# A change to a kernel

A Trainium2 kernel in raw Bass. Each change is traced through the code before it is run; then its result is given, and at the end why.

## The inputs

From the reference program:

~~~python
D_MODEL = 1024
BATCH = 1
SEQ = 256
DEPTH = 2
N_EVEN = (DEPTH + 1) // 2
N_ODD = DEPTH // 2
EPS = 1e-6
ROPE_THETA = 10000.0
Q_BLOCK = 128
GDN_HEADS = 4
GDN_DK = 128
GDN_DV = 128
GDN_CONV = 4
GDN_CHUNK = 64
GDN_QK = GDN_HEADS * GDN_DK
GDN_V = GDN_HEADS * GDN_DV
GDN_CONV_CH = 2 * GDN_QK + GDN_V
MOBA_HEADS = 4
MOBA_DH = 128
MOBA_BLOCK = 256
MOBA_TOPK = 3
MOBA_W = MOBA_HEADS * MOBA_DH
HY_SIZES = (GDN_CONV_CH, GDN_V, GDN_HEADS, GDN_HEADS, MOBA_W, MOBA_W, MOBA_W)
HY_IN = sum(HY_SIZES)
HY_SPLITS = tuple(int(i) for i in np.cumsum(HY_SIZES)[:-1])
HY_OUT = GDN_V + MOBA_W
MLA_HEADS = 8
MLA_Q_RANK = 512
MLA_KV_RANK = 256
MLA_NOPE = 128
MLA_ROPE = 64
MLA_V = 128
MLA_IN = MLA_Q_RANK + MLA_KV_RANK + MLA_ROPE
PEER_HEADS = 8
PEER_NKEYS = 128
PEER_EXPERTS = PEER_NKEYS * PEER_NKEYS
PEER_DKEY = 256
PEER_TOPK = 16
PEER_TOK_CHUNK = 128
GRID_W = 64
CTX_LEN = 256
N_EVEN_2 = (DEPTH + 1) // 2
N_ODD_2 = DEPTH // 2
H_A = 4
DK_A = 128
DV_A = 128
H_B = 4
DK_B = 64
def setup_inputs(seed=0):
    out = dict(first_inputs(seed))
    for name, value in second_inputs(seed + 1).items():
        if name != "x":
            out[name + "_2"] = value
    return out
def setup_inputs(seed=0):
    import zlib
    import numpy as np
    out = dict(_drawn_inputs(seed))
    spreads = {}
    factors = {'norm_mix': 6.027,
     'norm_ffn': 4.104,
     'gdn_o_norm': 8.0,
     'mla_q_norm': 8.0,
     'mla_kv_norm': 8.0,
     'norm_g_2': 2.801,
     'hgrn_lb_2': 5.147,
     'ab_out_g_2': 8.0,
     'attn_qk_g_2': 8.0}
    for name, (base, spread) in spreads.items():
        noise = np.random.default_rng([zlib.crc32(name.encode()), seed]).standard_normal(out[name].shape)
        drawn = base * np.exp(spread * noise) if base else spread * noise
        out[name] = jnp.asarray(drawn.astype(out[name].dtype))
    for name, factor in factors.items():
        out[name] = (out[name] * factor).astype(out[name].dtype)
    return out
~~~

## The kernel

This version passes the check below. Parts that the changes do not touch are left out, as marked.

~~~python
from contextlib import ExitStack, contextmanager
import numpy as np
import concourse.bass as bass
from concourse import mybir
F32 = mybir.dt.float32
F32R = mybir.dt.float32r
U32 = mybir.dt.uint32
I32 = mybir.dt.int32
ALU = mybir.AluOpType
ACT = mybir.ActivationFunctionType
AX_X = mybir.AxisListType.X
P = 128
# ... lines 13 to 15 left out
TC = 256
TA = T + TC
TT = T // P
LAT = slice(TC, TA)
# ... lines 20 to 29 left out
PH = 8
TOPK = 16
FF = 2816
FT = FF // P
# ... lines 34 to 45 left out
        self.sem = ctx.enter_context(nc.semaphore(name))
        self.n = 0
    def up(self, by=1):
        self.n += by
        return self.n
class Space:
    def __init__(self, tensor, size):
        self.tensor, self.size, self.at = tensor, size, 0
    def take(self, *shape, dt=None):
        n = int(np.prod(shape))
        assert self.at + n <= self.size, (self.at, n, self.size)
# ... lines 57 to 67 left out
class Norm:
    def __init__(self, core, source, work, root, warm=False):
        self.core, self.source, self.work, self.root, self.spare = core, source, work, root, work[:, KT - 1, :]
        self.n, self.warm, self.hosted, self.counted = source.shape[2], warm, 0, False
# ... lines 72 to 109 left out
    def tensor_norm(self, pe):
# ... lines 111 to 114 left out
        if self.hosted:
            if self.own:
                pe.wait_ge(c.padded.sem, self.padded0 + 1)
            c.aside_products(pe, 0, 8)
# ... lines 119 to 125 left out
        if self.hosted > 1:
            c.aside_products(pe, 8, 16)
# ... lines 128 to 131 left out
class Entry(Norm):
    def __init__(self, core, cols, gain, parts, work, hi, lo, room, keep=False, keys=None, counted=False):
# ... lines 134 to 137 left out
        self.hosted = 0
        self.counted = counted
    def host(self, jobs, own=None):
        c = self.core
        c.begin_aside(jobs, (7, 4))
        self.hosted, self.own, self.padded0 = len(jobs), own is not None, c.padded.n
        if self.own:
            c.row, c.pad = own
        c.n_used += 4 * self.hosted
        c.products_at += 8 * self.hosted
    def sync_begin(self, sp):
        c = self.core
        for j in range(self.hosted):
            c.fetch_group(sp, j)
        for j in range(self.hosted):
            c.store_row(sp, j)
    def sync_end(self, sp):
        c = self.core
        if self.hosted and self.own:
            sp.wait_ge(c.row_stored.sem, c.stored0 + sum(16 * job[3] for job in c.jobs))
    def finish(self):
# ... lines 159 to 164 left out
        if self.hosted:
            c.row_moved.up(self.hosted), c.row_stored.up(sum(16 * job[3] for job in c.jobs))
# ... lines 167 to 213 left out
                x = c.xT[:, k, self.cols.start + a:self.cols.start + b]
                ins = v.scalar_tensor_tensor(self.work[:, k, a:b], x, self.col[:, j * KT + k:j * KT + k + 1],
                                             ps[:, 6, a:b], ALU.mult, ALU.mult)
            ins.then_inc(c.entry_scaled.sem, 1)
            if k:
                low(k - 1)
        low(KT - 1)
    def tensor_tile(self, pe, k):
        pe.wait_ge(self.core.entry_low.sem, self.at[self.core.entry_low] + k + 1)
class GatedExit:
    def __init__(self, core, o, gates, gain, room, high, low, rows_of):
        self.core, self.o, self.gain, self.high, self.low, self.rows_of, self.hosted = core, o, gain, high, low, rows_of, 0
        M = 2 * HEADS
        self.squares, self.rows, self.pick = room.take(M, TA), room.take(TA)[0:M, :], room.take(M, P)[0:M]
        self.selector = room.take(2 * M - 1)
        self.gate = lambda m: gates[m // HEADS][:, m % HEADS, :]
        self.banks = (4, 5, 6, 7, 1, 2)
        self.bank = lambda m: self.banks[m % len(self.banks)]
        self.ready = core.b
        self.at = {x: x.n for x in (self.ready, core.squared, core.summed, core.inverted, core.rooted, core.widened,
# ... lines 234 to 241 stand in the diff
        c, M = self.core, 2 * HEADS
        if self.hosted:
            c.row_moved.up(self.hosted), c.row_stored.up(sum(16 * job[3] for job in c.jobs))
            c.close_aside()
        self.ready.up(), c.squared.up(M), c.summed.up(), c.inverted.up(), c.rooted.up(), c.widened.up(M)
        c.normalised.up(M), c.entry_high.up(M), c.entry_low.up(M)
    def sync_begin(self, sp):
        name, n_c, m0, m1, bank = self.rows_of[1:]
        self.core.rows_load(sp, name, n_c, m0, m1)
        for j in range(self.hosted):
            self.core.fetch_group(sp, j)
        for j in range(self.hosted):
            self.core.store_row(sp, j)
    def sync_end(self, sp):
        pass
    def scalar_begin(self, act):
        c = self.core
        for m in range(2 * HEADS):
            c.nc.scalar.activation(self.squares[:, m, :], self.o[:, m, :], ACT.Square).then_inc(c.squared.sem, 1)
    def scalar_root(self, act):
# ... lines 262 to 275 left out
        for m in range(M):
            v.scalar_tensor_tensor(self.gate(m), self.o[:, m, :], self.gain[:, m:m + 1], self.gate(m), ALU.mult, ALU.mult)
    def vector_root(self, dve):
        c, v, M = self.core, self.core.nc.vector, 2 * HEADS
        dve.wait_ge(c.summed.sem, self.at[c.summed] + 1)
        v.tensor_scalar(self.rows, c.ps[0:M, 0, :], 1.0 / P, EPS, ALU.mult, ALU.add).then_inc(c.dve_done.sem, 1)
        dve.wait_ge(c.dve_done.sem, c.dve_done.up())
        v.reciprocal(self.rows, self.rows).then_inc(c.inverted.sem, 1)
        out, name, n_c, m0, m1, bank = self.rows_of
        c.rows_add(dve, out, n_c, m0, m1, bank)
    def vector_parts(self, dve):
        c, v = self.core, self.core.nc.vector
        def low(m):
            dve.wait_ge(c.entry_high.sem, self.at[c.entry_high] + m + 1)
            v.tensor_tensor(self.low(m), self.o[:, m, :], self.high(m).bitcast(F32), ALU.subtract).then_inc(c.entry_low.sem, 1)
        for m in range(2 * HEADS):
            dve.wait_ge(c.widened.sem, self.at[c.widened] + m + 1)
            v.tensor_tensor(self.o[:, m, :], self.gate(m), c.ps[:, self.bank(m), :], ALU.mult).then_inc(c.normalised.sem, 1)
            if m:
                low(m - 1)
        low(2 * HEADS - 1)
# ... lines 297 to 304 stand in the diff
            ins = mm(c.ps[0:M, 0, :], self.selector[:, M - 1 - m:2 * M - 1 - m], self.squares[:, m, :],
# ... lines 306 to 313 stand in the diff
                pe.wait_ge(c.normalised.sem, self.at[c.normalised] + m + 1 - len(self.banks))
            mm(c.ps[:, self.bank(m), :], self.pick[:, m, :], self.rows, start=True, stop=True).then_inc(c.widened.sem, 1)
    def tensor_tile(self, pe, k):
        pe.wait_ge(self.core.entry_low.sem, self.at[self.core.entry_low] + k + 1)
class Core:
    def __init__(self, nc, ctx, dram, order):
        self.nc, self.dram = nc, dram
        sb = lambda name, n: ctx.enter_context(nc.sbuf_tensor(name, [P, n], F32))
        self.ring = sb("ring", RING * UNIT)
        self.small = Space(sb("small", 1496), 1496)
        self.xT = sb("x_sb", KT * TA)[:, :].rearrange("p (k t) -> p k t", k=KT)
        self.hsplit = ctx.enter_context(nc.sbuf_tensor("h_split", [P, 2, KT, T], F32R))
        self.ps = ctx.enter_context(nc.psum_tensor("ps", [P, 8, 512], F32))
        sig = lambda name: Signal(nc, ctx, name)
        self.arrived = [sig(f"slot{i}_arrived") for i in range(RING)]
        self.unit_used = sig("unit_used")
        self.tile_done = sig("tile_done")
        self.bank_free = sig("bank_free")
        self.pair_free = [sig("even_bank_free"), sig("odd_bank_free")]
        self.loaded, self.cond_loaded = sig("small_loaded"), sig("condition_loaded")
        self.padded = sig("condition_padded")
# ... lines 335 to 350 left out
        self.row_moved = sig("mod_row_moved")
        self.row_stored = sig("mod_row_stored")
        self.rows_back, self.rows_turned = sig("mod_rows_back"), sig("mod_rows_turned")
        self.jobs, self.products_at, self.to_keep = [], 0, []
# ... lines 355 to 359 left out
        self.n_loaded = self.n_used = 0
    def open_work(self, name, arena, slots, extra=1696):
# ... lines 362 to 369 left out
        if slots:
            self.split = self.work.enter_context(self.nc.sbuf_tensor(f"projection_split_{name}", [P, slots, 2, UNIT], F32R))
# ... lines 372 to 382 left out
    def stream(self, sp, n_units):
        end = min(self.n_used + n_units + RING, len(self.order))
# ... lines 385 to 406 left out
    def fetch(self, sp, u):
        if u >= len(self.order):
            return
        assert u == self.n_loaded
# ... lines 411 to 416 left out
    def project(self, n_m, kt, tile, takes, out_of="scalar"):
        units = n_m * kt // TPU
        assert n_m * kt % TPU == 0
        loops = n_m // 8 if kt == TPU and n_m >= 16 else 0
        pair = out_of == "pair"
        u0, t0 = self.n_used, self.tile_done.n
        free = self.pair_free if pair else [self.bank_free] * 2
        f0 = [x.n for x in free]
        ends = [(s + 1) * kt % TPU == 0 for s in range(n_m)]
# ... lines 426 to 479 left out
        self.n_used += units
# ... lines 481 to 494 left out
    def linear_tokens(self, n_m, kt, h, tiles, out):
        nc = self.nc
        assert TPU % kt == 0
# ... lines 498 to 512 left out
    def project_parts(self, split, n_m, kt, moving, takes_act, takes_dve=None, then_dve=None, entry=None,
# ... lines 514 to 516 left out
        assert n_m * kt % TPU == 0
        turns = (units - 1) // 8 if kt == TPU and units > 16 else 0
        u0 = self.n_used
# ... lines 520 to 526 left out
        assert add_up is None or not turns
# ... lines 528 to 545 left out
        with self.block() as block:
# ... lines 547 to 554 left out
            def _(act):
                def step(s, i):
                    if entry and i is None and s == 0:
                        entry.scalar_begin(act)
                        if entry.hosted:
                            entry.scalar_root(act)
                            self.keep_row(act, 0)
# ... lines 562 to 565 left out
                    if entry and i is None and s == 0:
# ... lines 567 to 569 left out
                        for j in range(1, entry.hosted):
                            self.keep_row(act, j)
# ... lines 572 to 635 left out
        self.n_used += units
# ... lines 637 to 645 left out
    def linear_normed(self, split, n_m, kt, moving, y, parts, gain, room, entry=None, ready=0):
        nc, v = self.nc, self.nc.vector
        c0, n = parts[0][0].start, moving(0, 0).shape[-1]
        total, squares, col = room.take(n), room.take(2, n), room.take(len(parts), KT)
# ... lines 650 to 661 left out
        def add_up(dve, m, evicted):
# ... lines 663 to 668 left out
            if m == 0:
                ins = v.tensor_copy(total, squares[:, 0, :])
            else:
                dve.wait_ge(added.sem, added0 + m)
                ins = v.tensor_tensor(total, total, squares[:, m % 2, :], ALU.add)
            ins.then_inc(added.sem, 1)
        self.project_parts(split, n_m, kt, moving, take, entry=entry, ready=ready, add_up=add_up)
        scales_made.up(), added.up(n_m)
        return total
    def add_streamed(self, y, parts, total, counted=True, jobs=None):
        nc, v, mm, ps = self.nc, self.nc.vector, self.nc.tensor.matmul, self.ps
        mark = self.arena.at
        c0, c1 = parts[0][0].start, parts[-1][0].stop
        n = c1 - c0
        nt = n // P
        diagonal, root, squares = self.arena.take(n), self.arena.take(nt), self.arena.take(KT, n)
        x = self.xT[:, :, c0:c1]
        scaled, summed, folded = self.a, self.c, self.e
        counts, inverted, rooted, diagonals, widened = (self.entry_counted, self.inverted, self.rooted, self.diagonals,
                                                        self.widened)
        QUARTERS = 4
        per = KT // QUARTERS
# ... lines 691 to 697 stand in the diff
                for t in range(nt):
                    ins = mm(ps[:, 5, t:t + 1], total[:, t * P:(t + 1) * P], self.ones[:, 0:1], start=True, stop=True)
                ins.then_inc(counts.sem, 1)
                if jobs:
                    self.aside_products(pe, 0, 8)
                else:
# ... lines 704 to 713 stand in the diff
                    for t in range(nt):
                        ins = mm(ps[:, 5, 16 + t:17 + t], squares[:, 0, t * P:(t + 1) * P], self.ones[:, 0:1],
                                 start=True, stop=True)
                    ins.then_inc(counts.sem, 1)
            @block.vector
            def _(dve):
                dve.wait_ge(counts.sem, at[counts] + 1)
                v.tensor_scalar(root, ps[:, 5, 0:nt], 1.0 / D, EPS, ALU.mult, ALU.add).then_inc(self.dve_done.sem, 1)
                dve.wait_ge(self.dve_done.sem, self.dve_done.up())
                v.reciprocal(root, root).then_inc(inverted.sem, 1)
                dve.wait_ge(rooted.sem, at[rooted] + 1)
                for t in range(nt):
                    ins = v.tensor_scalar(diagonal[:, t * P:(t + 1) * P], self.ident, root[:, t:t + 1], None, ALU.mult)
                ins.then_inc(diagonals.sem, 1)
                dve.wait_ge(widened.sem, at[widened] + 1)
                rooted_rows = ps[:, 6, 0:n].unsqueeze(1).broadcast_to([P, per, n])
                part = lambda i: slice(i * per, (i + 1) * per)
                fold = (lambda i: (squares[:, part(0), :], squares[:, part(i), :])) if counted else None
                for i in range(QUARTERS + 1):
                    if i < QUARTERS:
# ... lines 734 to 739 left out
                        dve.wait_ge(self.squared.sem, at[self.squared] + i - 1)
                        if i > 3:
                            dve.wait_ge(folded.sem, at[folded] + i - 3)
                        a, b = fold(i - 2)
                        v.tensor_tensor(a, a, b, ALU.add).then_inc(folded.sem, 1)
                if counted:
                    dve.wait_ge(self.squared.sem, at[self.squared] + QUARTERS)
                    dve.wait_ge(folded.sem, at[folded] + QUARTERS - 2)
                    a, b = fold(QUARTERS - 1)
                    v.tensor_tensor(a, a, b, ALU.add).then_inc(folded.sem, 1)
                    dve.wait_ge(folded.sem, at[folded] + QUARTERS - 1)
                    v.tensor_tensor(squares[:, 0, :], squares[:, 0, :], squares[:, 1, :], ALU.add).then_inc(folded.sem, 1)
            @block.scalar
            def _(act):
                act.wait_ge(inverted.sem, at[inverted] + 1)
                nc.scalar.activation(root, root, ACT.Sqrt).then_inc(rooted.sem, 1)
                if jobs:
                    self.keep_row(act, 0)
                if counted:
                    for i in range(QUARTERS):
# ... lines 760 to 774 stand in the diff
        scaled.up(QUARTERS), summed.up(QUARTERS), counts.up()
        if counted:
            self.squared.up(QUARTERS), folded.up(QUARTERS)
        self.arena.at = mark
    def column_sums(self, blocks, n, accumulate, bank=4):
        nc = self.nc
        with self.block() as block:
            @block.tensor
            def _(pe):
                for j, x in enumerate(blocks):
                    dst = self.ps[:, bank, 0:n] if accumulate else self.ps[:, bank + j, 0:n]
                    nc.tensor.matmul(dst, self.ones, x, start=(j == 0 or not accumulate),
                                     stop=(j == len(blocks) - 1 or not accumulate))
    def inverse_root(self, out, sums, scale, eps=EPS):
        nc = self.nc
        a = self.a
        with self.block() as block:
            @block.vector
            def _(dve):
                nc.vector.tensor_scalar(out, sums, scale, eps, ALU.mult, ALU.add).then_inc(self.dve_done.sem, 1)
                dve.wait_ge(self.dve_done.sem, self.dve_done.up())
# ... lines 796 to 863 left out
    def begin_aside(self, jobs, banks):
        assert not self.jobs
        self.jobs, self.aside_banks, self.products_at, self.aside_unit = jobs, banks, 0, self.n_used
        self.moved0, self.stored0 = self.row_moved.n, self.row_stored.n
    def aside_limit(self, n):
        first = self.products_at
        return first, min(first + n, 8 * len(self.jobs), first // 8 * 8 + 8 * len(self.aside_banks))
    def aside_products(self, pe, first, last):
        banks, unit0, moved0 = self.aside_banks, self.aside_unit, self.moved0
        for i in range(first, last):
            name, g, c0, n_c = self.jobs[i // 8]
            k, u = i % 8, unit0 + i // 2
            if i % 2 == 0 or i == first:
                self.await_unit(pe, u)
            if k < 4 and (k == 0 or i == first) and i // 8 >= len(banks):
                pe.wait_ge(self.row_moved.sem, moved0 + i // 8 + 1 - len(banks))
            q = k % 4 * 32
            ins = self.nc.tensor.matmul(self.ps[q:q + 32, banks[i // 8 % len(banks)], :], self.pad[:, k, c0, :],
                                        self.slot(u)[:, i % 2 * 512:i % 2 * 512 + 512], start=(k < 4), stop=(k >= 4))
            if i % 2:
                ins.then_inc(self.unit_used.sem, 1)
    def aside_counted(self, block, first, last):
# ... lines 886 to 890 left out
        self.n_used += len(units)
        self.products_at = last
        self.to_keep += [j for j in range(first // 8, last // 8)]
    def aside(self, block, n, cross=False):
# ... lines 895 to 898 left out
        def _(pe):
            self.aside_products(pe, first, last)
# ... lines 901 to 905 left out
    def keep_row(self, act, j):
        name, g, c0, n_c = self.jobs[j]
        act.wait_ge(self.unit_used.sem, self.aside_unit + 4 * (j + 1))
        if self.stored0 + j:
            act.wait_ge(self.row_stored.sem, self.stored0 + 16 * n_c * j)
        self.nc.scalar.activation(self.row, self.ps[:, self.aside_banks[j % len(self.aside_banks)], :], ACT.Copy
                                  ).then_inc(self.row_moved.sem, 1)
    def store_row(self, sp, j):
        name, g, c0, n_c = self.jobs[j]
        sp.wait_ge(self.row_moved.sem, self.moved0 + j + 1)
        for c in range(n_c):
            sp.dma_start(self.dram[f"rows_{name}"][g // 4, :, c, g % 4 * 4:g % 4 * 4 + 4, :].rearrange("q m p -> q (m p)"),
                         self.row[c:P:32, :]).then_inc(self.row_stored.sem, 16)
    def fetch_group(self, sp, j):
        for u in range(self.aside_unit + 4 * j, self.aside_unit + 4 * (j + 1)):
            self.fetch(sp, u + RING)
    def groups_hosted(self, first, n):
        kept = [j for j in range(first, first + n - 1)]
        self.row_moved.up(n - 1), self.row_stored.up(sum(16 * self.jobs[j][3] for j in kept))
        self.n_used += 4 * n
        self.products_at += 8 * n
        self.to_keep = [first + n - 1]
    def keep_rows(self, block):
        groups, self.to_keep = self.to_keep, []
        @block.scalar
        def _(act):
            for j in groups:
                self.keep_row(act, j)
        @block.sync
        def _(sp):
            for j in groups:
                self.store_row(sp, j)
        self.row_moved.up(len(groups)), self.row_stored.up(sum(16 * self.jobs[j][3] for j in groups))
    def end_aside(self):
        with self.block() as block:
            self.aside(block, 8 * len(self.jobs), True)
            @block.sync
            def _(sp):
                sp.wait_ge(self.row_stored.sem, self.row_stored.n)
        assert self.products_at == 8 * len(self.jobs) and not self.to_keep
        self.jobs = []
    def close_aside(self):
        assert self.products_at == 8 * len(self.jobs) and not self.to_keep
        self.jobs = []
# ... lines 950 to 952 left out
    def rows_load(self, sp, name, n_c, m0, m1, bias=None, stored=None):
        sp.wait_ge(self.row_stored.sem, self.row_stored.n if stored is None else stored)
# ... lines 955 to 1054 left out
    def attention(self, heads, n_keys, scale, scores, value, causal, hosted=0, rows=None, first_out=0, inner=None):
# ... lines 1056 to 1061 left out
        start = [sum(T - first[j] for j in range(k)) for k in range(nk + 1)]
        DEPTH = 3
        prob = [self.arena.take(TT, n_keys) for _ in range(DEPTH)]
        turned = [self.arena.take(nk * T) for _ in range(2)]
        top, total = [self.arena.take(TT) for _ in range(DEPTH)], [self.arena.take(TT) for _ in range(DEPTH)]
# ... lines 1067 to 1077 left out
        hosted0 = self.products_at
        out = lambda g, part: self.hsplit[:, part, first_out + g, :]
        u0, split = self.n_used + hosted // 2, self.split
        with self.block() as block:
            @block.tensor
            def _(pe):
                for h in range(heads + 3):
# ... lines 1085 to 1090 left out
                    if hosted and 1 <= h <= heads:
                        self.aside_products(pe, hosted0 + (h - 1) * hosted // heads, hosted0 + h * hosted // heads)
# ... lines 1093 to 1114 left out
            def _(dve):
                for h in range(heads + 4):
# ... lines 1117 to 1138 left out
                    if 1 <= h <= heads:
                        g = h - 1
                        dve.wait_ge(weighed.sem, base[weighed] + g + 1)
                        v.reciprocal(total[g % DEPTH], total[g % DEPTH]).then_inc(self.dve_done.sem, 1)
                        dve.wait_ge(self.dve_done.sem, self.dve_done.up())
                        for qt in range(TT):
                            p = prob[g % DEPTH][:, qt, 0:seen[qt]]
                            ins = v.tensor_scalar(p, p, total[g % DEPTH][:, qt:qt + 1], None, ALU.mult)
# ... lines 1147 to 1161 left out
            def _(act):
                for h in range(heads + 3):
                    if hosted > 8 and h == heads // 2 + 2:
                        self.keep_row(act, hosted0 // 8)
# ... lines 1166 to 1172 left out
                    if h < heads:
# ... lines 1174 to 1176 left out
                        for qt in range(TT):
                            ins = s.activation(prob[h % DEPTH][:, qt, 0:seen[qt]], score(h, qt), ACT.Exp,
                                               bias=top[h % DEPTH][:, qt:qt + 1],
                                               scale=scale if rows is None else rows[:, 0, h * TT + qt:h * TT + qt + 1],
                                               accum_out=total[h % DEPTH][:, qt:qt + 1])
# ... lines 1182 to 1191 left out
            if hosted:
                groups = range(hosted0 // 8, (hosted0 + hosted) // 8)
                @block.sync
                def _(sp):
                    for j in groups:
                        self.fetch_group(sp, j)
                        if j != groups[-1]:
                            self.store_row(sp, j)
# ... lines 1200 to 1311 left out
    def hybrid_inputs(self, c, r):
# ... lines 1313 to 1337 left out
        u0, f0, hi0, mul0 = self.n_used, free.n, hi_done.n, mul_done.n
# ... lines 1339 to 1341 left out
        up = lambda x: x.n + 1
        convolve_at = [5 + m * 3 // 2 for m in range(2 * HEADS)]
        decays_at = [8, 11, 14, 15]
        with self.block() as block:
# ... lines 1346 to 1354 left out
            def _(pe):
# ... lines 1356 to 1376 left out
                for t in range(TT):
                    for k in range(KT):
                        ins = nc.tensor.matmul(ps[:, 4, t * 8:(t + 1) * 8], self.hT[:, k, TC + t * P:TC + (t + 1) * P],
                                               c["gates"][:, k, :], start=(k == 0), stop=(k == KT - 1))
# ... lines 1381 to 1577 left out
        self.n_used += N_M + N_V
        free.n += N_M + N_V
    def hybrid(self, c):
# ... lines 1581 to 1600 left out
        self.begin_aside([("mod_0", g, 0, 1) for g in range(4, 12)] + [("mod_1", g, 0, 1) for g in range(10)], (7, 6))
# ... lines 1602 to 1632 left out
        group0 = self.products_at // 8
        assert self.products_at % 8 == 0
# ... lines 1635 to 1639 left out
        with self.block() as block:
            @block.tensor
            def _(pe):
                for n in range(rounds):
# ... lines 1644 to 1648 left out
                    self.aside_products(pe, 8 * (group0 + n), 8 * (group0 + n) + 4)
# ... lines 1650 to 1654 left out
                    self.aside_products(pe, 8 * (group0 + n) + 4, 8 * (group0 + n) + 8)
# ... lines 1656 to 1665 left out
            def _(act):
                for n in range(rounds):
# ... lines 1668 to 1670 left out
                    if n:
                        self.keep_row(act, group0 + n - 1)
            @block.sync
            def _(sp):
                for n in range(rounds):
                    self.fetch_group(sp, group0 + n)
                    if n:
                        self.store_row(sp, group0 + n - 1)
# ... lines 1679 to 1713 left out
        group0 = self.products_at // 8
        assert self.products_at % 8 == 0
        with self.block() as block:
            @block.tensor
            def _(pe):
                for n in range(chunks):
# ... lines 1720 to 1727 left out
                    self.aside_products(pe, 8 * (group0 + n), 8 * (group0 + n) + 4)
# ... lines 1729 to 1740 left out
                    self.aside_products(pe, 8 * (group0 + n) + 4, 8 * (group0 + n) + 8)
# ... lines 1742 to 1765 left out
            def _(act):
                for n in range(1, chunks):
                    self.keep_row(act, group0 + n - 1)
            @block.sync
            def _(sp):
                for n in range(chunks):
                    self.fetch_group(sp, group0 + n)
                    if n:
                        self.store_row(sp, group0 + n - 1)
# ... lines 1775 to 1786 left out
        with self.block() as block:
# ... lines 1788 to 1791 left out
            def _(sp):
                self.rows_load(sp, "mod_0", 1, 16, 48, None, self.stored0 + 16 * 8)
# ... lines 1794 to 1825 left out
    def peer(self, name, subkeys, gate_col, gain, scale, shift, hosted=()):
# ... lines 1827 to 1830 left out
        split = work.enter_context(nc.sbuf_tensor(f"split_{name}", [P, SPLITS, 2, UNIT], F32R))
# ... lines 1832 to 1841 left out
        if hosted:
            entry.host(hosted, (A.take(512), A.take(KT, 64).rearrange("p k (j c) -> p k j c", j=2)))
# ... lines 1844 to 1853 left out
        mx, total = A.take(PH), A.take(PH)
# ... lines 1855 to 1868 left out
        unit0 = self.n_used
# ... lines 1870 to 1877 left out
        with self.block() as block:
            @block.vector
            def _(dve):
# ... lines 1881 to 1949 left out
                for i, t in enumerate(HALVES):
# ... lines 1951 to 1984 left out
                    v.tensor_reduce(total, gate, AX_X, ALU.add).then_inc(done.sem, 1)
                    after()
                    v.reciprocal(total, total).then_inc(done.sem, 1)
                    after()
                    v.tensor_tensor(gate, gate, hw(total), ALU.mult).then_inc(found.sem, 1)
# ... lines 1990 to 2111 left out
        self.n_used += KEYS
# ... lines 2113 to 2116 left out
        unit0 = self.n_used
# ... lines 2118 to 2186 left out
        self.n_used += KEYS
# ... lines 2188 to 2213 left out
    def latent_inputs(self, c, entry, low, q, kn, vt):
# ... lines 2215 to 2224 left out
        u0, f0, t0 = self.n_used, free.n, self.tile_done.n
# ... lines 2226 to 2239 left out
        with self.block() as block:
# ... lines 2241 to 2315 left out
            def _(act):
# ... lines 2317 to 2336 left out
                self.keep_row(act, 0)
# ... lines 2338 to 2417 left out
        self.n_used += N_U
        free.n += N_L + len(tiles)
        A.at = mark
    def latent_attention(self, c, gain, scale, shift):
# ... lines 2422 to 2429 left out
        entry.host([("ada_0", 1, 1, 2)])
        self.latent_inputs(c, entry, low, q, kn, vt)
        self.begin_aside([("ada_0", 2, 1, 2)], (7,))
# ... lines 2433 to 2489 left out
    def swiglu(self, name, parts, gain_in, gain_out, counted, follow, hosted=()):
# ... lines 2491 to 2494 left out
        hidden = outer.enter_context(nc.sbuf_tensor(f"hidden_{name}", [P, 2, FT, n], F32R))
        slots = 2 if n > T else 4
        split = outer.enter_context(nc.sbuf_tensor(f"split_{name}", [P, slots, 2, UNIT], F32R))
        inner = ExitStack()
        h_parts = inner.enter_context(nc.sbuf_tensor(f"h_parts_{name}", [P, 2, KT, n], F32R))
        room = inner.enter_context(nc.sbuf_tensor(f"entry_{name}", [P, len(parts) * KT + n // P], F32))
# ... lines 2501 to 2505 left out
        if hosted:
            pad = work[:, 0, :].rearrange("p (k j c) -> p k j c", k=KT, j=2)
            entry.host(hosted, (flat(self.selT[:, 0:2, :]), pad))
# ... lines 2509 to 2535 left out
        room = inner.enter_context(nc.sbuf_tensor(f"room_{name}", [P, size], F32))
        self.arena = Space(room, size)
        y = inner.enter_context(nc.sbuf_tensor(f"y_{name}", [P, KT, n], F32))
        gates = [(c, g) for c, _, _, g in parts]
        total = self.linear_normed(split, KT, FT, lambda part, k: hidden[:, part, k, :], y, gates, gain_out, self.arena)
        self.add_streamed(y, gates, total, follow)
        inner.close()
        outer.close()
    def hgrn_heads(self, q, k, logf, value, resets, masks, out):
# ... lines 2545 to 2560 left out
        for n in range(len(items) + 2):
# ... lines 2562 to 2578 left out
            with self.block() as block:
# ... lines 2580 to 2631 left out
                if back:
                    at0, at1 = self.aside_limit(8)
                    @block.tensor
                    def _(pe):
# ... lines 2636 to 2648 left out
                        self.aside_products(pe, at0, min(at0 + 4, at1))
# ... lines 2650 to 2655 left out
                        for c in range(1, NC):
# ... lines 2657 to 2660 left out
                            if c == NC // 2:
                                self.aside_products(pe, min(at0 + 4, at1), at1)
# ... lines 2663 to 2679 left out
    def values_and_gates(self, c, r, proj, logf, resets, vt, pick, halves):
# ... lines 2681 to 2695 left out
        u0, f0 = self.n_used, free.n
        up = lambda x: x.n + 1
        with self.block() as block:
# ... lines 2699 to 2702 left out
            def _(pe):
                for k in range(KT):
                    ins = nc.tensor.matmul(ps[:, 4, :], c["gates"][:, k, :], self.hT[:, k, :],
# ... lines 2706 to 2833 left out
        self.n_used += M
        free.n += M
    def mlstm(self, c, r, qk, v_tok, out, pick, halves):
# ... lines 2837 to 2855 left out
        hosted0 = self.products_at // 8
        with self.block() as block:
            @block.tensor
            def _(pe):
# ... lines 2860 to 2898 left out
                for h in range(HEADS):
# ... lines 2900 to 2903 left out
                    self.aside_products(pe, 8 * (hosted0 + h), 8 * (hosted0 + h) + 8)
# ... lines 2905 to 2957 left out
            def _(act):
# ... lines 2959 to 2971 left out
                for h in range(HEADS):
# ... lines 2973 to 2975 left out
                    if h + 1 < HEADS:
                        self.keep_row(act, hosted0 + h)
# ... lines 2978 to 2980 left out
            def _(sp):
                for h in range(HEADS):
                    self.fetch_group(sp, hosted0 + h)
                    if h + 1 < HEADS:
                        self.store_row(sp, hosted0 + h)
# ... lines 2986 to 2989 left out
    def recurrent(self, c, gains, mods):
# ... lines 2991 to 2997 left out
        with ExitStack() as parts:
            h_parts = parts.enter_context(nc.sbuf_tensor("h_parts_recurrent", [P, 2, KT, TA], F32R))
            split = parts.enter_context(nc.sbuf_tensor("split_recurrent_in", [P, 2, 2, UNIT], F32R))
            room = parts.enter_context(nc.sbuf_tensor("entry_recurrent", [P, 2 * KT + 4], F32))
            entry = Entry(self, everything, gains[0], [(0, TC, mods[1][1], mods[0][1], True), (TC, TA, mods[1][0], mods[0][0], True)],
                          self.hT, lambda k: h_parts[:, 0, k, :], lambda k: h_parts[:, 1, k, :], room, keep=True)
            entry.host([("ada_0", g, 1, 2) for g in range(4, 6)])
# ... lines 3005 to 3011 left out
        pick = rest_room.enter_context(nc.sbuf_tensor("row_choice", [P, 2 * HEADS, P], F32R))
        halves = rest_room.enter_context(nc.sbuf_tensor("row_halves", [P, TA], F32R))[:, :]
        mark_room = A.at
        logf, resets = A.take(8, TA), [self.hT[:, 6 + d, :] for d in range(2)]
        inner = A.at
        r = self.mlstm_room()
        self.values_and_gates(c, r, proj, logf, resets, vt, pick, halves)
        self.begin_aside([("ada_0", g, 1, 2) for g in range(6, 12)] + [("ada_1", g, 1, 2) for g in range(8)], (7,))
        self.mlstm(c, r, qk, vt[:, :, HEADS * P:], lambda h: o[:, HEADS + h, :], pick, halves)
        A.at = inner
        self.hgrn_heads(lambda h: q[:, h, :], lambda h, d: z[:, d * HEADS + h, :],
                        lambda h, d: logf[:, d * HEADS + h, :], vt, resets, c["chunk_mask"], lambda h: o[:, h, :])
        self.end_aside()
        rest_room.close()
        A = self.arena = outer_arena
        with ExitStack() as parts:
            o_parts = parts.enter_context(nc.sbuf_tensor("o_parts_recurrent", [P, 2, KT, TA], F32R))
            split = parts.enter_context(nc.sbuf_tensor("split_recurrent_out", [P, 2, 2, UNIT], F32R))
            gates = [(slice(0, TC), mods[2][1]), (LAT, mods[2][0])]
            y = self.hT
# ... lines 3032 to 3042 stand in the diff
        n = sum(x.shape[1] for x, gain in parts)
        w = 512
        squares, rows = A.take(n), A.take(n // P)
        pieces = [(x, i, gain) for x, gain in parts for i in range(0, x.shape[1], w)]
        per = w // P
        squared, counted, inverted, rooted, diagonals, widened = (self.squared, self.summed, self.inverted, self.rooted,
                                                                  self.diagonals, self.widened)
        with self.block() as block:
            @block.scalar
            def _(act):
                for j, (x, i, g) in enumerate(pieces):
                    nc.scalar.activation(squares[:, j * w:(j + 1) * w], x[:, i:i + w], ACT.Square).then_inc(squared.sem, 1)
                act.wait_ge(inverted.sem, inverted.n + 1)
                nc.scalar.activation(rows, rows, ACT.Sqrt).then_inc(rooted.sem, 1)
            @block.tensor
            def _(pe):
                for j in range(len(pieces)):
                    pe.wait_ge(squared.sem, squared.n + j + 1)
                    for t in range(j * per, (j + 1) * per):
                        ins = nc.tensor.matmul(ps[:, bank, t:t + 1], squares[:, t * P:(t + 1) * P], self.ones[:, 0:1],
# ... lines 3063 to 3092 left out
    def grouped_inputs(self, c, entry, q, k, vt, q_rows):
# ... lines 3094 to 3108 left out
        u0, f0 = self.n_used, free.n
# ... lines 3110 to 3269 left out
        self.n_used += N_M
        free.n += N_M
        A.at = mark
    def grouped_attention(self, c, gains, mods):
# ... lines 3274 to 3277 left out
        inner = A.at
        room = A.take(2 * KT + 4)
        entry = Entry(self, slice(0, TA), gains[0], [(0, TC, mods[1][1], mods[0][1], False), (TC, TA, mods[1][0], mods[0][0], True)],
                      self.hT, lambda k: self.hsplit[:, 0, k, :], lambda k: self.hsplit[:, 1, k, :], room,
                      keep=True, counted=True)
        self.grouped_inputs(c, entry, q, k, vt, q_rows)
        A.at = inner
        def scores(h, qt, dst, n, stop):
            return nc.tensor.matmul(dst, q[:, h, qt * P:(qt + 1) * P], k[:, h * GQ_KV // GQ_H, 0:n],
                                    start=True, stop=stop)
        def value(h, kt):
            g = h * GQ_KV // GQ_H
            return vt[:, kt, g * P:(g + 1) * P]
        self.attention(GQ_H, TA, float(P) ** -0.5, scores, value, False, 0, q_rows)
        y = A.take(KT, T)
        gates = [(LAT, mods[2][0])]
        total = self.linear_normed(self.split, KT, KT, self.latent_part, y, gates, gains[1], A, ready=1)
        self.add_streamed(y, gates, total)
        A.at = mark
ORDER = [("mod_0", 0, 16), ("hy_in", 0, None), ("mod_0", 16, 48), ("mod_1", 0, 40), ("hy_out", 0, None), ("mod_1", 40, 48),
# ... lines 3298 to 3304 stand in the diff
    with ExitStack() as ctx:
        core = Core(nc, ctx, dram, ORDER)
        s = core.small
        core.constants()
        core.small_cols = s.take(KT)
        core.selT = s.take(3, T)
        xL = core.xT[:, :, LAT]
        cond = s.take(KT, 3)
        mod = s.take(6 * KT, 2)
        bias = s.take(6 * KT)
        gains = s.take(KT, 5)
        norm_g = s.take(KT, 8)
        core.cond, core.bias = cond, bias
        core.open_work("layer0", 24512, 4, 1184)
        s = core.extra
        c = {"gates": s.take(KT, 8), "conv": s.take(12, 4), "a_log": s.take(HEADS), "dt_bias": s.take(HEADS),
             "decay": s.take(HEADS), "o_norm": s.take(1), "rot": s.take(P), "cos": s.take(T), "sin": s.take(T)}
        core.arena.at = T
        pos_i, pos = core.arena.take(T, dt=I32), core.arena.take(T)
        freq = s.take(2)
        core.begin_aside([("mod_0", g, 0, 1) for g in range(4)], (7, 4))
        pairs = [(bias, dram["mod_b_0"]), (gains, dram["gains"]), (norm_g, dram["norm_g"]),
                 (c["gates"], dram["hy_gates"]), (c["conv"], dram["conv"]), (c["a_log"], dram["a_log"]),
# ... lines 3328 to 3331 left out
        core.causal_add = s.take(T + P)
# ... lines 3333 to 3335 left out
        with core.block() as block:
            @block.scalar
            def _(act):
# ... lines 3339 to 3347 left out
                core.keep_row(act, 0)
# ... lines 3349 to 3351 left out
                for j in range(1, 4):
                    core.keep_row(act, j)
# ... lines 3354 to 3381 left out
            def _(sp):
# ... lines 3383 to 3385 left out
                for j in range(4):
                    core.fetch_group(sp, j)
                    if j:
                        core.store_row(sp, j - 1)
                core.store_row(sp, 3)
            @block.tensor
            def _(pe):
                pe.wait_ge(core.padded.sem, 1)
                core.aside_products(pe, 0, 8)
                norm.tensor_norm(pe)
                core.aside_products(pe, 8, 32)
        norm.finish_norm()
        core.groups_hosted(0, 4)
        core.row_moved.up(), core.row_stored.up(16)
        core.to_keep = []
# ... lines 3401 to 3403 left out
        core.arena.at = 0
# ... lines 3405 to 3439 left out
        core.causal_add = s.take(T + P)
# ... lines 3441 to 3444 left out
        core.begin_aside([("ada_0", 0, 1, 2)], (7,))
# ... lines 3446 to 3478 left out
        core.arena.at = 0
# ... lines 3480 to 3484 left out
        core.peer("layer1", dram["subkeys_1"], m[5], gains[:, :, 3], m[4], m[3], [("ada_0", 3, 1, 2)])
# ... lines 3486 to 3489 left out
        c = {"gates": s.take(KT, P), "gate_b": s.take(2), "conv": s.take(4, 3), "lb": s.take(8, 3), "lb_c": s.take(8),
             "rest": s.take(8), "out_g": s.take(8), "mod": mod}
        pairs = [(core.xT[:, :, 0:TC], dram["ctxT"]), (c["gates"], dram["ab_gates"]),
# ... lines 3493 to 3502 left out
        with core.block() as block:
# ... lines 3504 to 3511 left out
            def _(sp):
                core.rows_load(sp, "ada_0", 2, 0, 16, dram["ada_b_0"])
# ... lines 3514 to 3534 left out
        core.arena.at = 0
# ... lines 3536 to 3541 left out
        core.swiglu("ffn_0", [(CTX, mods[3][1], mods[4][1], mods[5][1]), (LAT, mods[3][0], mods[4][0], mods[5][0])],
                    gain[2], gain[3], True, True, [("ada_1", 11, 1, 2)])
# ... lines 3544 to 3549 left out
        with core.block() as block:
# ... lines 3551 to 3556 left out
            def _(sp):
                core.rows_load(sp, "ada_1", 2, 0, 48, dram["ada_b_1"])
# ... lines 3559 to 3599 left out
def layout(i):
# ... lines 3601 to 3637 left out
    a["ab_in"] = tiles(c([cut(0), cut(2), cut(3), cut(4), cut(5), cut(7), cut(1), cut(6)], 1))
# ... lines 3639 to 3646 left out
    a["lb"] = np.ascontiguousarray(i["hgrn_lb_2"].reshape(2, 3, 4, P).transpose(3, 0, 2, 1)).reshape(P, 8, 3)
    a["ab_out_g"] = columns(i["ab_out_g_2"][0])
    a["ab_out"] = tiles(i["ab_w_out_2"][0])
    a["gq_in"] = tiles(i["attn_w_qkv_2"][0])
    a["qk_g"] = np.ascontiguousarray(i["attn_qk_g_2"][0].T)
    a["gq_out"] = tiles(i["attn_w_out_2"][0])
    inv = np.power(np.float32(10000.0), -np.arange(0, 64, 2, dtype=np.float32) / 64)
    t = np.arange(T)
    ang = np.stack([(t // 64).astype(np.float32)[:, None] * inv, (t % 64).astype(np.float32)[:, None] * inv], 1)
    ang = np.stack([ang, ang], 2).reshape(T, P).T
    a["axial"] = np.ascontiguousarray(np.stack([np.cos(ang), np.sin(ang)], 1).astype(np.float32))
    return a
def kernel(**inputs):
    import concourse.bacc as bacc
    from concourse.bass_utils import run_bass_kernel_spmd
    nc = bacc.Bacc("TRN2", target_bir_lowering=False, num_devices=1)
    arrays = layout({k: np.asarray(v) for k, v in inputs.items()})
    dram = {n: nc.dram_tensor(f"in_{n}", a.shape, mybir.dt.from_np(a.dtype), kind="ExternalInput").ap()
            for n, a in arrays.items()}
    for l in range(2):
        for name, n_c in ((f"mod_{l}", 1), (f"ada_{l}", 2)):
            dram[f"rows_{name}"] = nc.dram_tensor(f"rows_{name}", (3, 4, n_c, 16, P), F32, kind="Internal").ap()
        dram[f"hidden_layer{l}"] = nc.dram_tensor(f"hidden_layer{l}", (KEYS, P, T), F32, kind="Internal").ap()
    dram["out"] = nc.dram_tensor("out", (P, KT, T), F32, kind="ExternalOutput").ap()
    program(nc, dram)
    r = run_bass_kernel_spmd(nc, [{f"in_{n}": a for n, a in arrays.items()}], core_ids=[0])
    out = r.results[0]["out"]
    return np.ascontiguousarray(out.transpose(2, 1, 0)).reshape(1, T, D)
~~~

## The check

Each version is built for the chip and then run in the instruction-level simulator with its race detector on. The run must end, and the outputs must be finite and agree with the reference within bounds. A version can fail by a data race, a semaphore race, a deadlock, NaN or inf, wrong values, a read of memory that it has not written, or a refusal by the build. The simulator fills memory that was never written with NaN and refuses most reads of bytes that still belong to an earlier tile. The race detector takes semaphore waits and drains, with what follows from them, as order. Queue order serves between TensorE's matmuls and transposes, except in the row-tile case below; on another engine it does not order a compute instruction's write after an earlier compute instruction's read, whatever the distance. It also counts as data races, when nothing orders them, two engines on one PSUM bank and 32-partition quadrant, reads included; two matmuls from different row tiles of one tiling mode into one bank and quadrant; and two Pool instructions in which different Q7 cores both read or both write the same 16 partitions, the cores being counted from each operand's start partition. A wait on an engine's compute instruction covers its earlier compute instructions. Most reads of SBUF or PSUM bytes last written under another tensor's name are refused, padding included.

## Change 1, to the kernel above

~~~diff
--- before.py
+++ after.py
@@ -234,8 +234,9 @@
                                     core.normalised, core.entry_high, core.entry_low)}
     def host(self, jobs):
         c = self.core
-        c.begin_aside(jobs, (7, 6))
-        self.banks, self.hosted = (4, 5, 1, 2), len(jobs)
+        assert len(jobs) == 1
+        c.begin_aside(jobs, (7,))
+        self.banks, self.hosted = (4, 5, 6, 1, 2), 1
         c.n_used += 4 * self.hosted
         c.products_at += 8 * self.hosted
     def finish(self):
@@ -297,8 +298,6 @@
     def tensor_norm(self, pe):
         c, mm, M = self.core, self.core.nc.tensor.matmul, 2 * HEADS
         out, name, n_c, m0, m1, bank = self.rows_of
-        if self.hosted:
-            c.aside_products(pe, 0, 8)
         pe.wait_ge(self.ready.sem, self.at[self.ready] + 1)
         for m in range(M):
             pe.wait_ge(c.squared.sem, self.at[c.squared] + m + 1)
@@ -306,8 +305,8 @@
                      start=(m == 0), stop=(m == M - 1))
         ins.then_inc(c.summed.sem, 1)
         c.rows_turn(pe, n_c, m0, m1, bank)
-        if self.hosted > 1:
-            c.aside_products(pe, 8, 16)
+        if self.hosted:
+            c.aside_products(pe, 0, 8)
         pe.wait_ge(c.rooted.sem, self.at[c.rooted] + 1)
         for m in range(M):
             if m >= len(self.banks):
@@ -691,7 +690,7 @@
         at = {s: s.n for s in (scaled, summed, folded, counts, inverted, rooted, diagonals, widened, self.squared)}
         moved0, stored0 = self.row_moved.n, self.row_stored.n
         if jobs:
-            self.begin_aside(jobs, (7,))
+            self.begin_aside(jobs, (7, 4))
         with self.block() as block:
             @block.tensor
             def _(pe):
@@ -704,10 +703,12 @@
                     mm(ps[:, 7, 0:T], self.ones, total[:, 0:T], start=True, stop=True)
                 pe.wait_ge(diagonals.sem, at[diagonals] + 1)
                 mm(ps[:, 6, 0:n], self.ones, diagonal, start=True, stop=True).then_inc(widened.sem, 1)
+                if jobs and len(jobs) > 1:
+                    self.aside_products(pe, 8, 16)
                 if counted:
                     pe.wait_ge(self.squared.sem, at[self.squared] + QUARTERS)
                     if jobs:
-                        pe.wait_ge(self.row_moved.sem, moved0 + 1)
+                        pe.wait_ge(self.row_moved.sem, moved0 + len(jobs))
                     for i in range(3):
                         mm(ps[:, 7, 0:T], self.ones, total[:, 0:T], start=True, stop=True)
                     pe.wait_ge(folded.sem, at[folded] + QUARTERS)
@@ -760,15 +761,18 @@
                         act.wait_ge(summed.sem, at[summed] + i + 1)
                         part = slice(i * per, (i + 1) * per)
                         nc.scalar.activation(squares[:, part, :], x[:, part, :], ACT.Square).then_inc(self.squared.sem, 1)
+                        if jobs and len(jobs) > 1 and i == 1:
+                            self.keep_row(act, 1)
             if jobs:
                 @block.sync
                 def _(sp):
-                    self.fetch_group(sp, 0)
-                    self.store_row(sp, 0)
-                    sp.wait_ge(self.row_stored.sem, stored0 + 16 * jobs[0][3])
-                self.row_moved.up(), self.row_stored.up(16 * jobs[0][3])
-                self.n_used += 4
-                self.products_at += 8
+                    for j in range(len(jobs)):
+                        self.fetch_group(sp, j)
+                        self.store_row(sp, j)
+                    sp.wait_ge(self.row_stored.sem, stored0 + sum(16 * job[3] for job in jobs))
+                self.row_moved.up(len(jobs)), self.row_stored.up(sum(16 * job[3] for job in jobs))
+                self.n_used += 4 * len(jobs)
+                self.products_at += 8 * len(jobs)
                 self.close_aside()
         for s in (inverted, rooted, diagonals, widened):
             s.up()
@@ -3032,11 +3036,11 @@
             leave = GatedExit(self, o, [gate_a, gate_b], c["out_g"], Space(flat(proj[:, 8:20, :]), 12 * TA),
                               lambda k: o_parts[:, 0, k, :], lambda k: o_parts[:, 1, k, :],
                               (c["mod"], "ada_0", 2, 16, 48, 3))
-            leave.host([("ada_1", g, 1, 2) for g in range(8, 10)])
+            leave.host([("ada_1", 8, 1, 2)])
             total = self.linear_normed(split, KT, KT, lambda part, k: o_parts[:, part, k, :], y, gates, gains[1],
                                        Space(flat(proj[:, 0:4, :]), 4 * TA), leave)
         A.at = mark
-        self.add_streamed(y, gates, total, jobs=[("ada_1", 10, 1, 2)])
+        self.add_streamed(y, gates, total, jobs=[("ada_1", g, 1, 2) for g in range(9, 11)])
     def head_norms(self, parts, bank, hosted=0):
         nc, ps, A = self.nc, self.ps, self.arena
         v = nc.vector
@@ -3298,7 +3302,7 @@
          ("peer_q_0", 0, None), ("experts_0", 0, None),
          ("ada_0", 0, 8), ("mla_in", 0, None), ("mla_ukv", 0, None), ("mla_uq", 0, None), ("ada_0", 8, 12), ("mla_out", 0, None),
          ("ada_0", 12, 16), ("peer_q_1", 0, None), ("experts_1", 0, None),
-         ("ada_0", 16, 24), ("ab_in", 0, None), ("ada_0", 24, 48), ("ada_1", 0, 40), ("ab_out", 0, None), ("ada_1", 40, 48),
+         ("ada_0", 16, 24), ("ab_in", 0, None), ("ada_0", 24, 48), ("ada_1", 0, 36), ("ab_out", 0, None), ("ada_1", 36, 48),
          ("ffn_in_0", 0, None), ("ffn_out_0", 0, None),
          ("gq_in", 0, None), ("gq_out", 0, None), ("ffn_in_1", 0, None), ("ffn_out_1", 0, None)]
 def program(nc, dram, stop=None):
~~~

### Trace

1. The hunks in order.
 - `GatedExit.host`: one job; aside banks `(7,)` instead of `(7, 6)`; widening banks `(4, 5, 6, 1, 2)`.
 - `tensor_norm`, two hunks: products 0..8 move from the head of the PE stream to behind `rows_turn`; products 8..16 go.
 - `add_streamed`, begin: aside banks `(7, 4)`.
 - `add_streamed`, PE: products 8..16 after the `widened` matmul; the `row_moved` wait becomes `moved0 + len(jobs)`.
 - `add_streamed`, ACT and SP: `keep_row(act, 1)` at `i == 1`; SP loops over the jobs; the counters scale with them.
 - `recurrent`: the exit hosts `ada_1` group 8, `add_streamed` hosts 9 and 10.
 - `ORDER`: `ada_1` splits at 36 instead of 40.

2. Widening banks. M is 8, so m = 0..7 uses 4, 5, 6, 1, 2, 4, 5, 6. The wait is `normalised` ≥ m + 1 - 5: m = 5 needs 1 (DVE has read m = 0 from bank 4), m = 6 needs 2 (bank 5), m = 7 needs 3 (m = 2, bank 6). Each reuse waits for the exact previous reader. Bank 0 holds the sums and bank 3 the turned rows; neither is in the list. Bank 7 carries only the aside product.

3. Can the projection write bank 6 while DVE reads m = 7 there? `tensor_tile` waits only for `entry_low` k + 1, so projection tile 0 can start during later DVE reads. The bank numbers in `project_parts` are left out. `Entry` gives evidence: its DVE loop reads `ps[:, 6, a:b]` for every k, with `low(k - 1)` released in between and the same `tensor_tile` wait. The projection already has to avoid bank 6 under that protocol. The old exit also left row 1 in bank 6 until ACT kept it during the projection. The new read is covered to that extent.

4. Does moving products 0..8 form a cycle? PE now waits `ready`, `squared` 1..8, increments `summed`, turns rows, then does the products, then waits `rooted`. ACT runs `scalar_begin` (8 squares), `scalar_root`, then `keep_row(act, 0)`. The root needs DVE's `inverted`, which needs only `summed`, before the products. `keep_row` needs `unit_used` at `aside_unit + 4`, which PE supplies without asking anything of ACT beyond the 8 squares that come before `keep_row`. SP runs `rows_load` first, waiting for already issued stores, then `fetch_group(0)`, then `store_row(0)`. `rows_turn` needs those rows, not the aside product. No edge returns.

5. Does bank 7 suffer in the exit? PE writes it once, and ACT reads it after the fourth `unit_used` increment; that bank and that reader stood before. `m = 3` now goes to bank 1, so no widening touches 7. `range(1, entry.hosted)` is empty, so no second keep is issued. `finish` adds 1 to `row_moved` and 32 to `row_stored`; `store_row` makes two DMAs of 16. `products_at` is 8 = 8 * 1, so `close_aside` holds.

6. Unit order. A group is 8 products, two per unit, so 4 units. Earlier blocks use `ada_1` groups 0..7 (units 0..32), the exit uses group 8 (32..36), then `ab_out`, then groups 9, 10 (36..44) and 11 in `swiglu` (44..48). The new `ORDER` has `("ada_1", 0, 36)`, `ab_out`, `("ada_1", 36, 48)`. It matches the consumption exactly. `n_used` gains 4 in the exit and 8 in `add_streamed`, so `assert u == self.n_loaded` keeps its sequence.

7. `add_streamed` on PE, with base B = `aside_unit`. Counts go to bank 5, products 0..7 to bank 7 (units B..B+3), the widening to bank 6, products 8..15 to bank 4 (units B+4..B+7). For i = 8, `i // 8 >= len(banks)` is 1 >= 2, false, so no row wait is taken; bank 4 has no earlier user in the printed lines of this block, so none is owed. Each k < 4 starts its own quadrant and k >= 4 adds to it, so the written bits of one quadrant are not cleared by another; the Trainium skill's PSUM page makes the clear per bank and written quadrant.

8. ACT against PE on banks. `keep_row(act, 0)` reads bank 7 after `unit_used` B+4 while PE may write 6 or 4: different banks. `keep_row(act, 1)` waits for B+8, which covers all products of bank 4. PE then writes bank 7 with the fillers only after `row_moved` reaches `moved0 + 2`, later than the row 0 read. DVE reads 5 and 6 only. No two engines share a bank unordered.

9. Deadlock in the ACT insertion? At i = 0 and i = 1 ACT waits `summed` 1 and 2, produced by DVE after `widened`. Then keep 1 needs PE's products, issued right after `widened` without a wait on `squared`, and `row_stored` at `stored0 + 32`. SP reaches that through `fetch_group(0)`, `row_moved` 1, and two DMAs. PE waits for `squared` 4 only after products 8..15. DVE waits on `squared` i - 1 and `folded`, which stalls it until ACT goes on, but keep 1 asks nothing of DVE. The chain ends.

10. Ring supply: SP fetches B + RING .. B + RING + 3, waits for row 0 to move, then fetches the next four. Row 0 needs only units B..B+3. SP's pause therefore cannot starve row 0. `fetch`'s body is left out, but its use is the same as in other multi-group hosts.

11. The shared `self.row`. Keep 0 waits for `stored0`, which includes the exit's unfinished store (32 from `finish`). Keep 1 waits for `stored0 + 16 * 2 * 1`, the full count of both row 0 DMAs. The row 1 DMAs are issued only after `row_moved` 2, so they cannot fill that count early; the Trainium skill's DMA page warns of exactly that with two transfers on one semaphore. SP finally waits for `stored0 + 64`.

12. Is `self.pad` still intact at products 8..15? The reads are now later than `root` and `diagonal` writes and may overlap the scaling and squaring. Where this layer's pad lies is in left-out lines. The old job already read the pad unordered with `root` after `counts`, and its row was stored unordered with the `squares` writes, so pad and row were not taken from the start of this scratch. Whether the pad shares bytes with `squares` cannot be read directly, yet the same pad serves across the recurrent blocks and comes again from neither this arena take nor `hT`.

13. Weighing. The riskiest new access is ACT's read of bank 4 for row 1 with its reuse of `self.row`; `act.wait_ge(self.unit_used.sem, self.aside_unit + 4 * (j + 1))` and the `row_stored` wait close it. Second is widening into bank 6, supported by `Entry`. The counts, unit order and waits agree. The residual doubt is hidden storage and projection banks; the forecast is a pass.

Verdict before the run: it passes the check (chance of passing: 88 in 100).

### Result

The version passed the check.

## Why change 1 passed

A near version failed with a semaphore race:

~~~text
SemaphoreRace: The program ends on core 0 but no engine of the core is ordered after these semaphore increments. Wait for each on core 0 before the program ends (a plain Pool drain also waits for Pool's own DMAs):
  semaphore $159 mod_row_stored: SP (I-30648) (incremented it to 1040), SP (I-30649) (incremented it to 1056)
~~~

From that version to this one:

~~~diff
--- before.py
+++ after.py
@@ -3041,5 +3041,5 @@
                                        Space(flat(proj[:, 0:4, :]), 4 * TA), leave)
         A.at = mark
-        self.add_streamed(y, gates, total)
+        self.add_streamed(y, gates, total, jobs=[("ada_1", g, 1, 2) for g in range(9, 11)])
     def head_norms(self, parts, bank, hosted=0):
         nc, ps, A = self.nc, self.ps, self.arena
@@ -3303,5 +3303,5 @@
          ("ada_0", 0, 8), ("mla_in", 0, None), ("mla_ukv", 0, None), ("mla_uq", 0, None), ("ada_0", 8, 12), ("mla_out", 0, None),
          ("ada_0", 12, 16), ("peer_q_1", 0, None), ("experts_1", 0, None),
-         ("ada_0", 16, 24), ("ab_in", 0, None), ("ada_0", 24, 48), ("ada_1", 0, 40), ("ab_out", 0, None), ("ada_1", 40, 48),
+         ("ada_0", 16, 24), ("ab_in", 0, None), ("ada_0", 24, 48), ("ada_1", 0, 36), ("ab_out", 0, None), ("ada_1", 36, 48),
          ("ffn_in_0", 0, None), ("ffn_out_0", 0, None),
          ("gq_in", 0, None), ("gq_out", 0, None), ("ffn_in_1", 0, None), ("ffn_out_1", 0, None)]
@@ -3673,5 +3673,5 @@
         dram[f"hidden_layer{l}"] = nc.dram_tensor(f"hidden_layer{l}", (KEYS, P, T), F32, kind="Internal").ap()
     dram["out"] = nc.dram_tensor("out", (P, KT, T), F32, kind="ExternalOutput").ap()
-    program(nc, dram, 6)
+    program(nc, dram)
     r = run_bass_kernel_spmd(nc, [{f"in_{n}": a for n, a in arrays.items()}], core_ids=[0])
     out = r.results[0]["out"]
~~~

The easiest place to break is the life of the exit's last row. `GatedExit.sync_begin` stores the hosted row with two DMAs of 16 on `mod_row_stored`, and its `sync_end` is `pass`, so nothing in the exit waits for them. In this version `add_streamed` has jobs: `keep_row(act, 0)` waits for `stored0`, which already counts the exit's 32, before overwriting `self.row`. SP then ends on `sp.wait_ge(self.row_stored.sem, stored0 + sum(16 * job[3] for job in jobs))`, which is `stored0` + 64.

The near version called `self.add_streamed(y, gates, total)` without jobs and stopped early through `program(nc, dram, 6)`. Its message names two SP increments, to 1040 and 1056. Recounted: 24 `mod` groups give 384, and 21 `ada` groups (12 of `ada_0`, 9 of `ada_1`) give 672, together 1056. They are the two stores of `ada_1` group 8, and no engine was ordered after them at the program's end. The rule is the message's: some engine of the core must be ordered after each DMA's increment before the end. The full program also reaches `rows_load(sp, "ada_1", ...)`, which waits for the count of stored rows. A full program without these jobs was not run.

Inside the new block, `unit_used` guards both banks and PE waits for `moved0 + len(jobs)` before reusing bank 7.

On a chip. No chip run of this version is shown, and a pass in the simulator leaves that open.

The trace in hindsight. The forecast was right. Step 11 decided it: both rows share `self.row`, and the waits at `stored0`, `stored0` + 32 and `stored0` + 64 recount correctly, the last being the kind of wait whose absence left the near version's stores open. Steps 2, 6, 7 and 9 recount correctly too. Step 3 rested on left-out projection banks and argued from `Entry`; step 10 rested on the left-out body of `fetch`; step 12 guessed where the pad lies. The pass settles those doubts for the simulator's checks only. The trace never asked whether the exit's stores are waited for before the program ends.

To carry over. When hosted row stores move between blocks and a block's `sync_end` is empty, find the later wait whose count includes those DMAs, and check that the program, or a shortened build of it, actually reaches that wait.
